# A change to a kernel

A Trainium2 kernel in raw Bass. Each change is traced through the code before it is run; then its result is given, and at the end why.

## The inputs

From the reference program:

~~~python
D_MODEL = 1024
BATCH = 1
SEQ = 256
DEPTH = 2
N_A_LAYERS = (DEPTH + 1) // 2
N_B_LAYERS = DEPTH // 2
DIFF_HEAD_DIM = 64
DIFF_V_DIM = 2 * DIFF_HEAD_DIM
DIFF_HEADS = D_MODEL // DIFF_V_DIM
MOBA_HEAD_DIM = 64
MOBA_HEADS = D_MODEL // MOBA_HEAD_DIM
MOBA_BLOCK = 256
MOBA_TOPK = 3
D_FF = 4 * D_MODEL
REL_BUCKETS = 32
REL_MAX_DIST = 128
REL_HEADS = 2 * DIFF_HEADS
Q_BLOCK = 128
DEEPNORM_ALPHA = (2 * DEPTH) ** 0.25
DEEPNORM_BETA = (8 * DEPTH) ** -0.25
LN_EPS = 1e-5
DEPTH_2 = 1
RET_HEADS = 4
RET_DK = 256
RET_DV = 256
RET_CHUNK = 128
MLA_HEADS = 8
MLA_NOPE = 128
MLA_ROPE = 64
MLA_V = 128
MLA_Q_LORA = 384
MLA_KV_LORA = 256
ATTN_BLOCK = 128
ROPE_THETA = 10000.0
N_GROUPS = 4
EXPERTS_PER_GROUP = 8
TOP_K = 2
D_EXPERT = 256
EPS = 1e-6
RET_QK_W = RET_HEADS * RET_DK
RET_V_W = RET_HEADS * RET_DV
MLA_V_W = MLA_HEADS * MLA_V
SPLITS = [RET_QK_W, RET_QK_W, RET_V_W, RET_V_W, MLA_Q_LORA, MLA_KV_LORA, MLA_ROPE, D_MODEL, D_MODEL]
IN_W = sum(SPLITS)
def setup_inputs(seed=0):
    out = dict(first_inputs(seed))
    for name, value in second_inputs(seed + 1).items():
        if name != "x":
            out[name + "_2"] = value
    return out
def setup_inputs(seed=0):
    import zlib
    import numpy as np
    out = dict(_drawn_inputs(seed))
    spreads = {}
    factors = {'lam_a': 8.0,
     'subln_a': 7.066,
     'b_ada_2': 2.784,
     'norm1_2': 6.261,
     'norm2_2': 4.839,
     'q_norm_2': 8.0,
     'kv_norm_2': 8.0,
     'b_grp_2': 6.046,
     'b_exp_2': 5.93,
     'final_norm_2': 2.834}
    for name, (base, spread) in spreads.items():
        noise = np.random.default_rng([zlib.crc32(name.encode()), seed]).standard_normal(out[name].shape)
        drawn = base * np.exp(spread * noise) if base else spread * noise
        out[name] = __import__('jax').numpy.asarray(drawn.astype(out[name].dtype))
    for name, factor in factors.items():
        out[name] = (out[name] * factor).astype(out[name].dtype)
    return out
~~~

## The kernel

This version passes the check below. Parts that the changes do not touch are left out, as marked.

~~~python
import math
from contextlib import ExitStack
import numpy as np
import concourse.bass as bass
from concourse import mybir
D = 1024
KT = D // 128
SEQ = 256
QT = SEQ // 128
D_FF = 4096
PAIRS = D_FF // 256
RING = 4
HALF = 1024
HIGHS = 4
RUN = 32
GROUPS = 128 // RUN
COPIES = GROUPS + RUN - 1
LOWS = 4
# ... lines 19 to 26 left out
MLA_SCALE = (128 + 64) ** -0.5
# ... lines 28 to 47 left out
B_ATT = [0, 48]
# ... lines 49 to 55 left out
B_GM = 123
B_RO = 127
# ... lines 58 to 64 stand in the diff
    return b < B_UQ or B_UQ + 3 <= b < B_MOE
def slot_of(b):
    return b % RING
def split_index(b):
    return b if b < B_UQ else b - 3
def half_index(b, k):
    return 2 * split_index(b) + k
# ... lines 72 to 75 left out
def program(nc, A):
# ... lines 77 to 79 left out
    with ctx:
# ... lines 81 to 94 left out
        o_tm = sb("o_tm", [128, QT, D])
        big = sb("big", [128, 6144])
# ... lines 97 to 108 left out
        lam_rows = stage[:, 0, 512:768]
# ... lines 110 to 117 left out
        head_ms = sb("head_ms", [128, QT, 8])
# ... lines 119 to 122 left out
        def con(name, rows=128):
            if name in LATE_AT:
                a, b = LATE_AT[name]
                if name == "mask":
                    return late_mask
                return stage[:, :, :].rearrange("p a b -> p (a b)")[:, a:b]
            a, b = CONST_AT[name]
            return consts[0:rows, a:b]
# ... lines 131 to 137 stand in the diff
        x_f = scr[:, 1, 0:1024].rearrange("p (b c n) -> p b c n", b=2, c=4)
        qn_t = big[:, 0:2048].rearrange("p (h t) -> p h t", h=8)
        kn_t = big[:, 2048:4096].rearrange("p (h t) -> p h t", h=8)
        v_mla = big[:, 4096:6144].rearrange("p (q n) -> p q n", q=2)
        ukv = (v_tm[:, :, :].rearrange("p q n -> p (q n)"), big[:, 4096:6144])
        rg = big[:, 0:2048].rearrange("p (q n) -> p q n", q=2)
# ... lines 144 to 187 left out
        def halves_of_tiles():
            return [(slice(4 * half, 4 * half + 4), slice(q * 128, (q + 1) * 128)) for q in range(QT)
# ... lines 190 to 197 stand in the diff
        up_bank, turn_bank, y_bank = pp[:, 0, :], pp[:, 1, :], (tp[:, 0, :], tp[:, 1, :])
        gather_bank = (turn_bank, y_bank[0], y_bank[1], turn_bank)
        def sem(name):
            return ctx.enter_context(nc.semaphore(name))
        w_full = [sem(f"w_full{i}") for i in range(RING)]
        e_full = [sem(f"e_full{i}") for i in range(12)]
        ada_full = [sem(f"ada_full{i}") for i in range(2)]
        S = {n: sem(n) for n in """
# ... lines 206 to 212 stand in the diff
            mla_merged wo_done out_stored out_ready
            r_stat r_rstd r_out lg_ready lg_copied lg_max lg_exp lg_m2 lg_e2 mask_ready pos_ready trips_ready
            sel_ready gsel_ready xe_ready xe_done e_used silu_done hid_done turn_ready turned_done y0_ready y0_done y1_done y0_low y1_low gate_done
            sums_ready final_chain
            """.split()}
# ... lines 218 to 222 left out
        def raw_half(b, k):
            s = ring[:, slot_of(b), :]
            if B_C <= b < B_RQK:
                return s[:, 704 * k:704 * k + 704]
            if is_cols(b):
                return s.rearrange("p (k n) -> p k n", k=8)[:, :, 128 * k:128 * k + 128]
            return s[:, HALF * k:HALF * k + HALF]
# ... lines 230 to 237 left out
        def high_half(b, k):
            return w_hi[:, half_index(b, k) % HIGHS, :]
        def low_half(b, k):
            return w_lo[:, half_index(b, k) % LOWS, :]
        def shaped(dst, raw):
            if len(raw.shape) == 3:
                return dst.rearrange("p (k n) -> p k n", k=raw.shape[1])
            return dst[:, 0:raw.shape[1]]
        @block.sync
        def _(sp):
# ... lines 248 to 257 left out
            def cols(a, n):
# ... lines 259 to 312 left out
            parts = [(w, 2 * pair + e) for pair in range(2) for w in (w1, w3, w2) for e in range(2)]
# ... lines 314 to 341 left out
        def _(pool):
# ... lines 343 to 356 left out
            pool.dma_start(lam_rows, bass.AP(A["lam_a"].tensor, 0, [[0, 128], [1, 256]])).then_inc(S["lam_in"], 16)
            pool.wait_ge(S["bias_copied"], 1)
            pool.dma_start(A["bias_dram"], bias_rows.unsqueeze(1).to_broadcast([16, COPIES, 512]))\
                .then_inc(S["bias_dram"], 16)
            pool.dma_start(brow[0:1, 0:4], A["b_grp_2"]).then_inc(S["small_in"], 16)
            pool.dma_start(brow[0:1, 4:36], A["b_exp_2"]).then_inc(S["small_in"], 16)
            link(pool.memset(mod[:, :], 0.0))
# ... lines 364 to 374 stand in the diff
                    if i >= 2:
                        pool.wait_ge(S["ada_step"], i - 1)
                    pool.dma_start(stage[:, i % 2, :], A["w_ada_2"][0, k * 128:(k + 1) * 128, j * 1024:(j + 1) * 1024])\
                        .then_inc(ada_full[i % 2], 16)
            def rows(src_g, src_b, i):
                pool.dma_start(rows_g, bass.AP(src_g.tensor, i * 1024, [[0, 128], [1, 1024]]))\
# ... lines 381 to 386 stand in the diff
            fetch(0, 26)
            pool.wait_ge(S["h_done"], 2)
            rows(A["ln1_g"], A["ln1_b"], 1)
            pool.wait_ge(S["h_done"], 3)
# ... lines 391 to 397 left out
            pool.wait_ge(S["o_done"], 20)
# ... lines 399 to 409 left out
            pool.wait_ge(S["half_used"], half_index(B_WO + 3, 1) + 1)
            link(pool.tensor_copy(place_t, turned[:, 0:256]))
            pool.tensor_copy(y_lo[:, 0, :], turned).then_inc(S["y0_low"], 1)
            pool.tensor_copy(y_lo[:, 1, :], turned).then_inc(S["y1_low"], 1)
        @block.tensor
        def _(pe):
            groups = [0]
            def transposes(items):
                g = groups[0]
                groups[0] += 1
                if g >= 2:
                    pe.wait_ge(S["tp_done"], g - 1)
                for off, src in items:
                    last = pe.transpose(tp[:, g % 2, off:off + 128], src, ident)
                last.then_inc(S["tp_ready"], 1)
            def tile_to_feature_major(src, q):
                for half in range(2):
                    transposes([(128 * j, src[:, q, (4 * half + j) * 128:(4 * half + j + 1) * 128])
                                for j in range(4)])
            def to_feature_major(src):
                for q in range(QT):
                    tile_to_feature_major(src, q)
            def transposed():
                pe.wait_ge(S["tp_done"], groups[0])
            inputs = [0]
            def input_split():
                if groups[0] - 1 in PLAIN:
                    transposed()
                else:
                    inputs[0] += 4
                    pe.wait_ge(S["x_split"], inputs[0])
            def columns_to_feature_major(src, g):
                transposes([(256 * k + 128 * q, src[:, q, 256 * g + 128 * k:256 * g + 128 * k + 128])
# ... lines 443 to 447 left out
            def half_ready(b, k):
                pe.wait_ge(S["lo_ready"], half_index(b, k) + 1)
# ... lines 450 to 453 left out
            def arrive(b):
                pe.wait_ge(w_full[slot_of(b)], 16 * (b // RING + 1))
            def tokens_out(b, freed=None, by_tile=False, before=lambda i, j: None, cuts=(0, 512, 1024)):
# ... lines 457 to 474 left out
                if by_tile:
# ... lines 476 to 481 left out
                    for j in range(4):
                        last = part(3, j, 1)
                        if j % 2 == 1:
                            last.then_inc(S["half_used"], 1)
            def features_out(b, bank, before=lambda j: None):
                for j in range(4):
# ... lines 488 to 496 left out
                    if k == 1:
                        last.then_inc(S["half_used"], 1)
            def scores(n, c):
                pe.wait_ge(S["q_done"], n // 2 + 1)
                pe.wait_ge(S["k_done"], n // 2 + 1)
                if c == 7:
                    pe.wait_ge(S["nmax_ready"], n)
                elif 2 <= c < 6:
                    pe.wait_ge(S["o_done"], n - 1)
                for m in range(2):
                    p = slice(64 * m, 64 * m + 64)
                    bank = head_bank(c, m)
                    pe.matmul(bank[:, 0:128], q_t[p, c, 0:128], k_t[p, c, 0:128], start=True, stop=True)
                    last = pe.matmul(bank[:, 128:384], q_t[p, c, 128:256], k_t[p, c, :], start=True, stop=True)
                last.then_inc(S["sc_ready"], 1)
            turned_at = {}
            def att_turn(layer, n, c):
                pe.wait_ge(S["attw_ready"], n + 1)
                for m in range(layer + 1):
                    transposes([(128 * j, prob[:, c % 2, m, 128 * j:128 * j + 128]) for j in range(3)])
                turned_at[n] = groups[0]
            def att_out(layer, n, c):
                pe.wait_ge(S["tp_done"], turned_at[n])
                if c == 6:
                    pe.wait_ge(S["nmax_ready"], n + 2)
                elif c == 7:
                    pe.wait_ge(S["o_done"], n)
                maps = (0,) if layer == 0 else (0, 1)
                pe.wait_ge(S["v_done"], layer + 1)
                for m in maps:
                    w = 128 if layer == 0 else 64
                    cols = slice(128 * c + w * m, 128 * c + w * m + w)
                    for q in range(QT):
                        out = head_bank(c, q)[:, 384 + w * m:384 + w * m + w]
                        for kb in range(q + 1):
                            j = 0 if q == 0 else 1 + kb
                            last = pe.matmul(out, prob_t[:, c % 2, m, 128 * j:128 * j + 128], v_tm[:, kb, cols],
                                             start=(kb == 0), stop=(kb == q))
                last.then_inc(S["o_ready"], 1)
            def attention(layer):
                b = B_ATT[layer]
                def vectors(i, j):
                    if layer == 0 and (i, j) == (3, 0):
                        pe.wait_ge(S["vec_in"], 16 * len(VEC))
                        pe.transpose(pp[:, 1, 0:128], vec_rows[:, :], ident).then_inc(S["vec_mm"], 1)
                tokens_out(b, before=vectors)
                pe.wait_ge(S["bias_copied"], 1)
                def queries(i, before=lambda j: None):
                    if layer + i:
                        pe.wait_ge(S["q_done"], 4 * layer + i)
                    features_out(b + 4 + 2 * i, pp[:, 0, :], before=before)
                def keys(i, before=lambda j: None):
                    if layer + i:
                        pe.wait_ge(S["k_done"], 4 * layer + i)
# ... lines 551 to 573 left out
                def heads(g, count):
                    if layer == 0:
                        pe.wait_ge(S["o_scaled"], count)
                    pe.wait_ge(S["o_done"], n + 2 * g + 2)
                    columns_to_feature_major(o_tm, g)
                def out_block(i, tiles, before=lambda j: None):
                    for j in range(4):
                        k, half = divmod(j, 2)
                        before(j)
                        if half == 0:
                            half_ready(b + 12 + i, k)
                        for q in tiles:
                            last = product(acc[:, 2 * q + half, :], x_parts(2 * i + k, slice(q * 128, (q + 1) * 128)),
                                           w_parts(b + 12 + i, k, slice(512 * half, 512 * half + 512)),
                                           start=(i == 0 and k == 0), stop=(i == 3 and k == 1))
                        if half == 1 and 1 in tiles:
                            last.then_inc(S["half_used"], 1)
                    return last
                heads(0, 1)
# ... lines 593 to 615 stand in the diff
            def norm_transposes(i):
                for q in range(QT):
                    pe.wait_ge(S["ln_out"], QT * i + q + 1)
                    for half in range(2):
                        transposes([(128 * j, o_tm[:, q, (4 * half + j) * 128:(4 * half + j + 1) * 128])
                                    for j in range(4)])
                input_split()
            def mlp(layer):
                b = B_MLP[layer]
                def up(v):
                    j = PAIRS * layer + v
                    if v >= 2:
                        pe.wait_ge(S["relu_done"], j - 1)
# ... lines 629 to 635 left out
                def down(v):
                    pe.wait_ge(S["hid_ready"], PAIRS * layer + v + 1)
                    for j in range(4):
# ... lines 639 to 642 left out
                        if j % 2 == 1:
                            last.then_inc(S["half_used"], 1)
# ... lines 645 to 805 left out
            for h in range(4):
                pe.wait_ge(S["st_ready"], h + 1)
                cols = slice(256 * h, 256 * h + 256)
# ... lines 809 to 940 left out
        def _(act):
            groups = [0]
            def copied(dsts, scales=None, shifts=None):
                g = groups[0]
                groups[0] += 1
                act.wait_ge(S["tp_ready"], g + 1)
                off = 0
                for i, dst in enumerate(dsts):
                    n = dst.shape[1] if len(dst.shape) == 2 else dst.shape[1] * dst.shape[2]
                    src = tp[:, g % 2, off:off + n]
                    if len(dst.shape) == 3:
                        src = src.rearrange("p (a b) -> p a b", a=dst.shape[1])
# ... lines 953 to 959 left out
                last.then_inc(S["tp_done"], 1)
            def to_feature_major(dst, scale=None, shift=None, fast=True):
                for q in range(QT):
                    for half in range(2):
                        fs = range(4 * half, 4 * half + 4)
                        if scale is None:
                            copied([dst[:, 4 * half:4 * half + 4, q * 128:(q + 1) * 128]])
                        else:
                            copied([dst[:, f, q * 128:(q + 1) * 128] for f in fs], [scale(f) for f in fs],
# ... lines 969 to 976 stand in the diff
                    plain[0] += 1
                    act.wait_ge(S["tp_ready"], g + 1)
                    dst = x_hi[(slice(None),) + place]
                    src = tp[:, g % 2, :].rearrange("p (a b) -> p a b", a=dst.shape[1])
                    if scale is None:
                        last = act.activation(dst, src, ACT.Copy)
                    else:
                        last = act.activation(dst, src, ACT.Identity, scale=scale)
                    last.then_inc(S["xh_ready"], 1)
            def to_input(scale, shift, halves=(0, 1)):
                for half in halves:
                    n = inputs[0]
                    inputs[0] += 1
                    assert groups[0] == SHIFTED_AT[n // 4] + n % 4
                    if n >= 2:
# ... lines 992 to 1015 stand in the diff
                    for q in range(QT):
                        cols = slice(0, 128) if q == 0 else slice(128, 384)
                        last = act.activation(prob[:, b, m, cols], prob[:, b, m, cols], ACT.Exp,
                                              bias=nmax[:, b, 2 * q + m:2 * q + m + 1],
                                              accum_out=esum[:, b, 2 * q + m:2 * q + m + 1])
                last.then_inc(S["exp_done"], 1)
            def attention(layer):
                b = B_ATT[layer]
                high(b + 2, n=2)
                if layer == 0:
                    act.wait_ge(S["vec_mm"], 1)
                    act.activation(vec[:, :], pp[:, 1, 0:128], ACT.Copy).then_inc(S["vec_done"], 1)
# ... lines 1028 to 1030 left out
                act.activation(v_tm[:, 1, :], acc[:, 2:4, :].rearrange("p a b -> p (a b)"), ACT.Copy)\
                    .then_inc(S["v_done"], 1)
# ... lines 1033 to 1039 left out
                def queries(i):
                    used(b + 4 + 2 * i)
                    act.activation(q_t[:, 2 * i:2 * i + 2, :].rearrange("p a b -> p (a b)"), pp[:, 0, :], ACT.Copy)\
                        .then_inc(S["q_done"], 1)
                def weights_turned(c):
                    for m in range(1 if layer == 0 else 2):
                        copied([prob_t[:, c % 2, m, :]])
# ... lines 1047 to 1058 stand in the diff
                def heads_root(first, last, count):
                    if layer == 0:
                        act.wait_ge(S["osq_ready"], count)
                        act.activation(head_rstd[:, :, first:last], head_ms[:, :, first:last], ACT.Sqrt)\
                            .then_inc(S["osq_rstd"], 1)
                scale = lam_s[:, 1:2] if layer == 0 else None
# ... lines 1065 to 1075 stand in the diff
                    exps(n + 2 * i - 1, 1)
# ... lines 1077 to 1098 stand in the diff
                act.wait_ge(S["ln_stat"], QT * i + q + 1)
                act.activation(rstd[:, q:q + 1], sr[:, q:q + 1], ACT.Sqrt).then_inc(S["ln_rstd"], 1)
# ... lines 1101 to 1110 left out
            def mlp(layer):
                b = B_MLP[layer]
                for v in range(PAIRS):
                    j = PAIRS * layer + v
                    used(b + max(2 * v - 1, 0))
                    if j >= 2:
                        act.wait_ge(S["hid_ready"], j - 1)
                    act.activation(relu[:, v % 2, :], pp[:, v % 2, :], ACT.Relu).then_inc(S["relu_done"], 1)
# ... lines 1119 to 1235 left out
            for q in range(QT):
                last = act.activation(route[:, q, 40:44], route[:, q, 0:4], ACT.Exp, bias=route[:, q, 36:37],
                                      accum_out=route[:, q, 37:38])
# ... lines 1239 to 1251 left out
            with act.Fori(0, steps) as i:
                for pair in range(2):
# ... lines 1254 to 1260 left out
                    act.activation(turned, turn_bank, ACT.Copy).then_inc(S["turned_done"], 1)
# ... lines 1262 to 1279 left out
        def _(dve):
# ... lines 1281 to 1288 left out
            def used(b):
                dve.wait_ge(S["half_used"], half_index(b, 1) + 1)
# ... lines 1291 to 1298 stand in the diff
                    hi, lo = x_hi[(slice(None),) + place], x_lo[(slice(None),) + place]
                    src = tp[:, g % 2, :].rearrange("p (a b) -> p a b", a=hi.shape[1])
                    if scale is None:
                        last = dve.tensor_tensor(lo, src, hi, ALU.subtract)
                    else:
                        last = dve.scalar_tensor_tensor(lo, src, scale, hi, ALU.mult, ALU.subtract)
                    last.then_inc(S["tp_done"], 1)
            def split_input():
                for q in range(QT):
                    for half in range(2):
                        n, g = inputs[0], input_groups[inputs[0]]
                        inputs[0] += 1
                        dve.wait_ge(S["tp_done"], g + 1)
                        at = slice(4 * half, 4 * half + 4), slice(q * 128, (q + 1) * 128)
# ... lines 1313 to 1328 stand in the diff
                    if i == 0:
                        dve.wait_ge(S["c_silu"], 1)
                        dve.wait_ge(S["badd_in"], 16)
                    dve.wait_ge(ada_full[i % 2], 16 * (i // 2 + 1))
                    if i >= 6:
                        dve.wait_ge(S["ada_step"], i - 5)
# ... lines 1335 to 1342 stand in the diff
                lam_init = 0.8 - 0.6 * math.exp(-0.3 * 0)
# ... lines 1344 to 1356 stand in the diff
                dve.tensor_scalar(nmax[:, b, :], nmax[:, b, :], -1.0, None, ALU.mult).then_inc(S["nmax_ready"], 1)
            def attention(layer):
                bl = B_ATT[layer]
                def keys(i):
                    used(bl + 5 + 2 * i)
# ... lines 1362 to 1369 stand in the diff
                    if layer == 1:
                        dve.reciprocal(rsum[:, b, :], esum[:, b, :]).then_inc(S["attw_ready"], 1)
# ... lines 1372 to 1377 left out
                    for q in range(QT):
                        cols = slice(0, 128) if q == 0 else slice(128, 384)
# ... lines 1380 to 1382 left out
                    for q in range(QT):
                        cols = slice(0, 128) if q == 0 else slice(128, 384)
# ... lines 1385 to 1387 left out
                    last.then_inc(S["attw_ready"], 1)
                def out(c):
                    if layer == 0:
                        return
                    b = c % 2
                    dve.wait_ge(S["o_ready"], 8 + c + 1)
                    for q in range(QT):
                        for m in range(2):
                            at = 128 * c + 64 * m
                            last = dve.tensor_scalar(o_tm[:, q, at:at + 64],
                                                     head_bank(c, q)[:, 384 + 64 * m:448 + 64 * m],
                                                     rsum[:, b, 2 * q + m:2 * q + m + 1], None, ALU.mult)
                    last.then_inc(S["o_done"], 1)
                low(bl + 2, n=3)
                if layer == 0:
# ... lines 1403 to 1405 left out
                    dve.tensor_reduce(lam_s[:, 0:2], lam_t[:, :, :], AX.X, ALU.add).then_inc(S["lam_ready"], 1)
                else:
                    gain_rows(2)
                low(bl + 5)
                if layer == 0:
                    mixing()
                low(bl + 6)
                keys(0)
# ... lines 1414 to 1420 stand in the diff
                def heads_scale(first, last, count):
                    if layer == 0:
                        dve.wait_ge(S["osq_rstd"], count)
                        for q in range(QT):
                            o3 = o_tm[:, q, 128 * first:128 * last].rearrange("p (h d) -> p h d", d=128)
                            r = head_rstd[:, q, first:last].unsqueeze(2).to_broadcast([128, last - first, 128])
                            ins = dve.tensor_tensor(o3, o3, r, ALU.mult)
                        ins.then_inc(S["o_scaled"], 1)
# ... lines 1429 to 1440 stand in the diff
                    if i == 3:
                        heads_scale(0, 4, 1)
                    keys(i)
                    if i < 3:
# ... lines 1445 to 1468 stand in the diff
                dve.wait_ge(S["rowsg_in"], 16 * count)
                dve.wait_ge(S["rowsb_in"], 16 * count)
                for q in range(QT):
                    link(dve.tensor_tensor(h_tm[:, q, :], o_tm[:, q, :], rows_g, ALU.mult))
                    last = dve.tensor_tensor(h_tm[:, q, :], h_tm[:, q, :], rows_b, ALU.add)
                    if q == 0:
                        link(last)
                last.then_inc(S["h_done"], 1)
                dve.wait_ge(S["h_done"], count)
# ... lines 1478 to 1489 left out
            def layer_norm(i, b):
                if i:
                    dve.wait_ge(S["h_done"], i)
# ... lines 1493 to 1495 left out
                def normalise(q):
                    dve.wait_ge(S["ln_rstd"], QT * i + q + 1)
# ... lines 1498 to 1582 left out
            def rotate(out1, out2, bank, cos, sin, done, count, tmp):
# ... lines 1584 to 1589 left out
                dve.tensor_tensor(out2, a[:, 1, :], b[:, 0, :], ALU.add).then_inc(done, 1)
                dve.wait_ge(done, count)
# ... lines 1592 to 1611 left out
            def rotate_rqk(i):
# ... lines 1613 to 1615 left out
                rotate(dst[:, 2 * h, :], dst[:, 2 * h + 1, :], pp[:, i % 2, :], con("cos_ret"), con("sin_ret"),
                       S["rk_done" if i % 2 else "rq_done"], h + 1, tmp if i < 2 else tmp_v)
            rotate_rqk(0)
            low(rqk_block(2))
            rotate_rqk(1)
            dve.wait_ge(S["tp_done"], TP_LATENTS)
            rotate(pe_rope[:, 4, :], pe_rope[:, 5, :], pe_rope[:, 4:6, :].rearrange("p a b -> p (a b)"),
                   con("cos_mla"), con("sin_mla"), S["kpe_done"], 1, tmp)
            for a in range(2):
                dve.wait_ge(S["uq_ready"], 4 + a + 1)
                dve.wait_ge(S["uq_done"], 4 + a)
                rotate(pe_rope[:, 2 * a, :], pe_rope[:, 2 * a + 1, :], pp[:, a, :], con("cos_mla"), con("sin_mla"),
                       S["uq_done"], 5 + a, tmp)
            def second(c):
                dve.wait_ge(S["exp_done"], 16 + c + 1)
                dve.reciprocal(rsum[:, c % 2, :], esum[:, c % 2, :]).then_inc(S["attw_ready"], 1)
            def out(c):
                dve.wait_ge(S["o_ready"], 16 + c + 1)
                for q in range(QT):
                    for m in range(2):
                        at = 256 * c + 128 * m
                        last = dve.tensor_scalar(o_mla[:, q, at:at + 128],
                                                 acc[:, 2 * (c % 2) + q, 128 * m:128 * m + 128],
# ... lines 1639 to 1645 stand in the diff
            first(0)
            first(1)
            low(rqk_block(4))
            second(0)
            second(1)
# ... lines 1651 to 1685 left out
            for q in range(QT):
                for h in range(4):
                    j = 4 * q + h
                    cols = slice(256 * h, 256 * h + 256)
# ... lines 1690 to 1701 left out
            for half in range(2):
                for q in range(QT):
                    cols = slice(512 * half, 512 * half + 512)
# ... lines 1705 to 1820 left out
            for r in range(ROUNDS):
                part = plan[:, r * STEPS:(r + 1) * STEPS, :].rearrange("p s (w q e) -> p s w q e", w=2, q=2)
                for q in range(QT):
                    src = posn[:, q, :].rearrange("p (s e) -> p s e", e=4)
# ... lines 1825 to 1934 left out
~~~

## The check

Each version is built for the chip and then run in the instruction-level simulator with its race detector on. The run must end, and the outputs must be finite and agree with the reference within bounds. A version can fail by a data race, a semaphore race, a deadlock, NaN or inf, wrong values, a read of memory that it has not written, or a refusal by the build. The simulator fills memory that was never written with NaN and refuses most reads of bytes that still belong to an earlier tile. The race detector takes semaphore waits and drains, with what follows from them, as order. Queue order serves between TensorE's matmuls and transposes, except in the row-tile case below; on another engine it does not order a compute instruction's write after an earlier compute instruction's read, whatever the distance. It also counts as data races, when nothing orders them, two engines on one PSUM bank and 32-partition quadrant, reads included; two matmuls from different row tiles of one tiling mode into one bank and quadrant; and two Pool instructions in which different Q7 cores both read or both write the same 16 partitions, the cores being counted from each operand's start partition. A wait on an engine's compute instruction covers its earlier compute instructions. Most reads of SBUF or PSUM bytes last written under another tensor's name are refused, padding included.

## Change 1, to the kernel above

~~~diff
--- before.py
+++ after.py
@@ -58,7 +58,7 @@
 B_MO = 131
 B_WO = 135
 B_MOE = 139
-PLAIN = [0, 1, 2, 3, 9, 10, 13, 15, 34, 35, 40, 43] + list(range(64, 76))
+PLAIN = [0, 1, 2, 3, 9, 10, 14, 15, 34, 35, 42, 43] + list(range(64, 76))
 SHIFTED_AT = [16, 20, 44, 48]
 TP_LATENTS = 56
 def is_split(b):
@@ -131,7 +131,7 @@
         ident = con("ident")
         vec_rows = scr[:, 1, 0:128]
         lam_t = scr[:, 1, 128:256].rearrange("p (a d) -> p a d", a=2)
-        bias = big[:, :].rearrange("p (h k) -> p h k", h=16)
+        bias = big[:, 0:4096].rearrange("p (h k) -> p h k", h=16)
         prob = scr[:, 0, :].rearrange("p (b m k) -> p b m k", b=2, m=2)
         prob_t = scr[:, 1, :].rearrange("p (b m k) -> p b m k", b=2, m=2)
         relu = scr[:, 0, 0:1024].rearrange("p (b n) -> p b n", b=2)
@@ -190,8 +190,10 @@
                     for half in range(2)]
         def quarter(g):
             return slice(2 * g, 2 * g + 2), slice(0, SEQ)
+        def head_banks(c):
+            return pp[:, :, :] if c >= 6 else acc[:, 2 * (c % 2):2 * (c % 2) + 2, :]
         def head_bank(c, m):
-            return pp[:, m, :] if c >= 6 else acc[:, 2 * (c % 2) + m, :]
+            return head_banks(c)[:, m, :]
         acc = ctx.enter_context(nc.psum_tensor("acc", [128, 4, 512], f32))
         pp = ctx.enter_context(nc.psum_tensor("pp", [128, 2, 512], f32))
         tp = ctx.enter_context(nc.psum_tensor("tp", [128, 2, 512], f32))
@@ -206,7 +208,7 @@
             w_used half_used hi_ready lo_ready xf_ready x_split xh_ready tile_ready sq_done u_split late_in mask_in consts_in x_in relb_in vec_in lam_in onehot_in rowsg_in rowsb_in small_in badd_in
             relb_set vecrow_set bias_mm bias_copied bias_dram bias_in vec_mm vec_done
             tp_ready tp_done x_ready v_done q_done k_done sc_ready nmax_ready exp_done attw_ready o_ready o_done
-            osq_ready osq_rstd o_scaled ln_stat ln_rstd ln_out h_done up_ready relu_done hid_ready hid_used
+            oms_done osq_ready osq_rstd o_scaled ln_stat ln_rstd ln_out h_done up_ready relu_done hid_ready hid_used
             dve_chain act_chain pool_chain lam_ready lam_exp lam_done c_silu ada_step ada_done mod_mm mod_done modc_done acc_taken
             lat_copied lat_stat lat_rstd lat_done rq_done rk_done uqr_in ukv_in ukv_used kpe_done uq_ready uq_done pe_done vmla_done
             rv_done sret_ready st_ready y_ready y_done hn_stat hn_rstd rg_done gr_done yret_ready ret_merged gm_done
@@ -364,11 +366,9 @@
             pool.dma_start(mod[0:1, :], A["b_ada_2"]).then_inc(S["badd_in"], 16)
             pool.wait_ge(S["bias_dram"], 16)
             t = A["bias_dram"].tensor
-            for cols, at in ((slice(128, 384), 127), (slice(0, 128), 255)):
-                for a in range(GROUPS):
-                    src = bass.AP(t, at + (512 - RUN) * a,
-                                  [[512 - 1, RUN], [COPIES * 512, 16], [1, cols.stop - cols.start]])
-                    pool.dma_start(bias[RUN * a:RUN * a + RUN, :, cols], src).then_inc(S["bias_in"], 16)
+            for a in range(GROUPS):
+                src = bass.AP(t, 127 + (512 - RUN) * a, [[512 - 1, RUN], [COPIES * 512, 16], [1, 256]])
+                pool.dma_start(bias[RUN * a:RUN * a + RUN, :, :], src).then_inc(S["bias_in"], 16)
             def fetch(start, end):
                 for i in range(start, end):
                     k, j = divmod(i, 6)
@@ -381,6 +381,7 @@
                     .then_inc(S["rowsg_in"], 16)
                 pool.dma_start(rows_b, bass.AP(src_b.tensor, i * 1024, [[0, 128], [1, 1024]]))\
                     .then_inc(S["rowsb_in"], 16)
+            pool.wait_ge(S["q_done"], 3)
             rows(A["ln1_g"], A["ln1_b"], 0)
             pool.wait_ge(S["h_done"], 1)
             rows(A["ln2_g"], A["ln2_b"], 0)
@@ -593,23 +594,23 @@
                 heads(1, 1)
                 split = groups[0]
                 att_out(layer, n + 4, 4)
+                att_turn(layer, n + 5, 5)
                 scores(n + 6, 6)
                 pe.wait_ge(S["tp_done"], split)
                 pe.wait_ge(S["o_done"], n + 5)
                 out_block(0, [0])
-                att_turn(layer, n + 5, 5)
+                scores(n + 7, 7)
+                att_out(layer, n + 5, 5)
                 out_block(1, [0])
-                att_out(layer, n + 5, 5)
+                att_turn(layer, n + 6, 6)
                 pe.wait_ge(S["o_done"], n + 6)
-                out_block(0, [1], lambda j: scores(n + 7, 7) if j == 2 else None)
-                out_block(1, [1])
-                att_turn(layer, n + 6, 6)
-                heads(2, 2)
+                out_block(0, [1])
+                att_out(layer, n + 6, 6)
+                att_turn(layer, n + 7, 7)
+                out_block(1, [1], lambda j: heads(2, 2) if j == 2 else None)
+                att_out(layer, n + 7, 7)
                 input_split()
-                out_block(2, [0, 1], lambda j: att_out(layer, n + 6, 6) if j == 2 else None)
-                att_turn(layer, n + 7, 7)
-                att_out(layer, n + 7, 7)
-                heads(3, 3)
+                out_block(2, [0, 1], lambda j: heads(3, 3) if j == 3 else None)
                 input_split()
                 out_block(3, [0]).then_inc(S["tile_ready"], 1)
                 out_block(3, [1])
@@ -969,8 +970,9 @@
                                    None if shift is None else [shift(f) for f in fs])
             inputs = [0]
             plain = [0]
-            def to_input_plain(scale=None, parts=None):
-                for place in (halves_of_tiles() if parts is None else map(quarter, parts)):
+            def to_input_plain(scale=None, parts=None, count=4):
+                at = plain[0] % 4
+                for place in (halves_of_tiles()[at:at + count] if parts is None else map(quarter, parts)):
                     g = groups[0]
                     groups[0] += 1
                     assert g == PLAIN[plain[0]]
@@ -992,24 +994,30 @@
                         act.wait_ge(S["x_split"], n - 1)
                     fs = range(4 * half, 4 * half + 4)
                     copied([x_f[:, n % 2, f % 4, :] for f in fs], [scale(f) for f in fs], [shift(f) for f in fs])
+            def high_part(b, k):
+                if k == 0:
+                    act.wait_ge(w_full[slot_of(b)], 16 * (b // RING + 1))
+                x = half_index(b, k)
+                if x >= HIGHS:
+                    act.wait_ge(S["half_used"], x - HIGHS + 1)
+                raw = raw_half(b, k)
+                act.activation(shaped(high_half(b, k), raw), raw, ACT.Copy).then_inc(S["hi_ready"], 1)
             def high(b, n=1):
                 for bb in range(b, b + n):
-                    act.wait_ge(w_full[slot_of(bb)], 16 * (bb // RING + 1))
                     for k in range(2):
-                        x = half_index(bb, k)
-                        if x >= HIGHS:
-                            act.wait_ge(S["half_used"], x - HIGHS + 1)
-                        raw = raw_half(bb, k)
-                        act.activation(shaped(high_half(bb, k), raw), raw, ACT.Copy).then_inc(S["hi_ready"], 1)
+                        high_part(bb, k)
             def column(name, i=0):
                 at = VEC[name][0] + i
                 return vec[:, at:at + 1]
             def used(b):
                 act.wait_ge(S["half_used"], half_index(b, 1) + 1)
-            to_input_plain()
+            to_input_plain(count=2)
+            high_part(B_ATT[0], 0)
+            to_input_plain(count=2)
+            high_part(B_ATT[0], 1)
             act.wait_ge(S["bias_mm"], 1)
             act.activation(bias_rows, pp[0:16, 0, :], ACT.Copy).then_inc(S["bias_copied"], 1)
-            high(B_ATT[0], n=2)
+            high(B_ATT[0] + 1)
             def exps(n, b):
                 act.wait_ge(S["nmax_ready"], n + 1)
                 for m in range(2):
@@ -1047,12 +1055,16 @@
                 def out(c):
                     if layer == 0:
                         act.wait_ge(S["o_ready"], c + 1)
-                        banks = pp if c >= 6 else acc[:, 2 * (c % 2):2 * (c % 2) + 2, :]
+                        act.activation(o_tm[:, :, 128 * c:128 * c + 128], head_banks(c)[:, :, 384:512], ACT.Copy)\
+                            .then_inc(S["o_done"], 1)
+                def squares(c):
+                    if layer == 0:
+                        act.wait_ge(S["o_done"], c + 1)
                         for q in range(QT):
-                            act.activation(lam_rows[:, 128 * q:128 * q + 128], banks[:, q, 384:512], ACT.Square,
-                                           accum_out=head_ms[:, q, c:c + 1])
-                        act.activation(o_tm[:, :, 128 * c:128 * c + 128], banks[:, :, 384:512], ACT.Copy)\
-                            .then_inc(S["o_done"], 1)
+                            last = act.activation(lam_rows[:, 128 * q:128 * q + 128],
+                                                  o_tm[:, q, 128 * c:128 * c + 128], ACT.Square,
+                                                  accum_out=head_ms[:, q, c:c + 1])
+                        last.then_inc(S["oms_done"], 1)
                 n = 8 * layer
                 queries(0)
                 high(b + 6, n=2)
@@ -1065,11 +1077,13 @@
                 for i in range(1, 4):
                     if i >= 2:
                         weights_turned(2 * i - 3)
+                    exps(n + 2 * i - 2, 0)
                     queries(i)
                     if i >= 2:
                         out(2 * i - 3)
-                    exps(n + 2 * i - 2, 0)
                     high(b + 6 + 2 * i)
+                    if i >= 2:
+                        squares(2 * i - 3)
                     if i == 3:
                         heads_root(0, 4, 1)
                     weights_turned(2 * i - 2)
@@ -1077,22 +1091,27 @@
                     if i < 3:
                         out(2 * i - 2)
                         high(b + 7 + 2 * i)
+                        squares(2 * i - 2)
                 to_input_plain(scale, range(2))
                 out(4)
                 high(b + 13)
+                squares(4)
                 weights_turned(5)
+                exps(n + 6, 0)
                 out(5)
-                exps(n + 6, 0)
+                squares(5)
+                weights_turned(6)
+                exps(n + 7, 1)
                 heads_root(4, 6, 2)
+                out(6)
+                squares(6)
+                weights_turned(7)
                 high(b + 14)
-                weights_turned(6)
                 to_input_plain(scale, [2])
-                exps(n + 7, 1)
-                out(6)
+                out(7)
+                squares(7)
+                heads_root(6, 8, 3)
                 high(b + 15)
-                weights_turned(7)
-                out(7)
-                heads_root(6, 8, 3)
                 to_input_plain(scale, [3])
                 high(B_MLP[layer])
             def norm_root(i, q):
@@ -1291,8 +1310,9 @@
             inputs = [0]
             input_groups = [g + i for g in SHIFTED_AT for i in range(4)]
             plain = [0]
-            def split_plain(scale=None, parts=None):
-                for place in (halves_of_tiles() if parts is None else map(quarter, parts)):
+            def split_plain(scale=None, parts=None, count=4):
+                at = plain[0] % 4
+                for place in (halves_of_tiles()[at:at + count] if parts is None else map(quarter, parts)):
                     g = PLAIN[plain[0]]
                     plain[0] += 1
                     dve.wait_ge(S["xh_ready"], plain[0])
@@ -1313,16 +1333,18 @@
                         link(dve.tensor_copy(x_hi[:, at[0], at[1]], x_f[:, n % 2, :, :]))
                         dve.tensor_tensor(x_lo[:, at[0], at[1]], x_f[:, n % 2, :, :], x_hi[:, at[0], at[1]],
                                           ALU.subtract).then_inc(S["x_split"], 1)
+            def low_part(b, k):
+                x = half_index(b, k)
+                dve.wait_ge(S["hi_ready"], x + 1)
+                if x >= LOWS:
+                    dve.wait_ge(S["half_used"], x - LOWS + 1)
+                raw = raw_half(b, k)
+                dve.tensor_tensor(shaped(low_half(b, k), raw), raw, shaped(high_half(b, k), raw),
+                                  ALU.subtract).then_inc(S["lo_ready"], 1)
             def low(b, n=1):
                 for bb in range(b, b + n):
                     for k in range(2):
-                        x = half_index(bb, k)
-                        dve.wait_ge(S["hi_ready"], x + 1)
-                        if x >= LOWS:
-                            dve.wait_ge(S["half_used"], x - LOWS + 1)
-                        raw = raw_half(bb, k)
-                        dve.tensor_tensor(shaped(low_half(bb, k), raw), raw, shaped(high_half(bb, k), raw),
-                                          ALU.subtract).then_inc(S["lo_ready"], 1)
+                        low_part(bb, k)
             def ada(start, end):
                 for i in range(start, end):
                     k, j = divmod(i, 6)
@@ -1335,8 +1357,11 @@
                     part = mod[:, j * 1024:(j + 1) * 1024]
                     dve.scalar_tensor_tensor(part, stage[:, i % 2, :], act_c[:, k:k + 1], part, ALU.mult, ALU.add)\
                         .then_inc(S["ada_done" if i == 47 else "ada_step"], 1)
-            split_plain()
-            low(B_ATT[0], n=2)
+            split_plain(count=2)
+            low_part(B_ATT[0], 0)
+            split_plain(count=2)
+            low_part(B_ATT[0], 1)
+            low(B_ATT[0] + 1)
             def mixing():
                 dve.wait_ge(S["lam_exp"], 1)
                 link(dve.tensor_tensor(lam_s[:, 0:1], lam_s[:, 3:4], lam_s[:, 2:3], ALU.subtract))
@@ -1344,13 +1369,12 @@
                 link(dve.tensor_scalar(lam_s[:, 0:1], lam_s[:, 0:1], -lam_init, None, ALU.add))
                 dve.wait_ge(S["vec_done"], 1)
                 link(dve.tensor_scalar(lam_s[:, 1:2], column("subln_a"), 1.0 - lam_init, None, ALU.mult))
-            def soft_first(k, b, bias_of, scale, bank_of):
+            def soft_first(k, b, pieces, scale):
                 dve.wait_ge(S["sc_ready"], k + 1)
                 if k >= 2:
                     dve.wait_ge(S["o_ready"], k - 1)
-                for m in range(2):
-                    last = dve.scalar_tensor_tensor(prob[:, b, m, :], bank_of(m)[:, 0:384], scale, bias_of(m),
-                                                    ALU.mult, ALU.add)
+                for cols, banks, added in pieces:
+                    last = dve.scalar_tensor_tensor(prob[:, b, :, cols], banks, scale, added, ALU.mult, ALU.add)
                 link(last)
                 dve.tensor_reduce(nmax[:, b, 0:2], prob[:, b, :, 0:128], AX.X, ALU.max)
                 link(dve.tensor_reduce(nmax[:, b, 2:4], prob[:, b, :, 128:384], AX.X, ALU.max))
@@ -1362,8 +1386,10 @@
                     dve.tensor_copy(k_t[:, 2 * i:2 * i + 2, :].rearrange("p a b -> p (a b)"), pp[:, 1, :])\
                         .then_inc(S["k_done"], 1)
                 def first(c):
-                    soft_first(8 * layer + c, c % 2, lambda m: bias[:, 2 * c + m, :], 0.125,
-                               lambda m: head_bank(c, m))
+                    banks, b2 = head_banks(c), bias[:, 2 * c:2 * c + 2, :]
+                    soft_first(8 * layer + c, c % 2,
+                               ((slice(0, 128), banks[:, :, 0:128], b2[:, :, 128:256]),
+                                (slice(128, 384), banks[:, :, 128:384], b2)), 0.125)
                 def second(c):
                     b = c % 2
                     dve.wait_ge(S["exp_done"], 8 * layer + c + 1)
@@ -1414,7 +1440,7 @@
                 low(bl + 7)
                 def heads_stat(first, last):
                     if layer == 0:
-                        dve.wait_ge(S["o_done"], last)
+                        dve.wait_ge(S["oms_done"], last)
                         ms = head_ms[:, :, first:last]
                         link(dve.tensor_scalar(ms, ms, 1.0 / 128, LN_EPS, ALU.mult, ALU.add))
                         dve.reciprocal(ms, ms).then_inc(S["osq_ready"], 1)
@@ -1429,12 +1455,12 @@
                 scale = lam_s[:, 1:2] if layer == 0 else None
                 for i in range(1, 4):
                     if layer == 0 and i == 1:
-                        dve.wait_ge(S["bias_in"], 16 * 2 * GROUPS)
+                        dve.wait_ge(S["bias_in"], 16 * GROUPS)
                     first(2 * i - 2)
                     if i >= 2:
                         out(2 * i - 3)
+                    second(2 * i - 2)
                     low(bl + 6 + 2 * i)
-                    second(2 * i - 2)
                     if i == 3:
                         heads_stat(0, 4)
                     first(2 * i - 1)
@@ -1445,24 +1471,24 @@
                         out(2 * i - 2)
                         second(2 * i - 1)
                         low(bl + 7 + 2 * i)
+                second(5)
                 split_plain(scale, range(2))
                 out(4)
-                second(5)
+                first(6)
                 low(bl + 13)
-                first(6)
                 out(5)
+                second(6)
+                first(7)
                 heads_stat(4, 6)
-                second(6)
+                second(7)
+                out(6)
                 heads_scale(4, 6, 2)
                 low(bl + 14)
                 split_plain(scale, [2])
-                first(7)
-                out(6)
-                low(bl + 15)
-                second(7)
                 out(7)
                 heads_stat(6, 8)
                 heads_scale(6, 8, 3)
+                low(bl + 15)
                 split_plain(scale, [3])
                 low(B_MLP[layer])
             def gain_rows(count):
@@ -1639,7 +1665,9 @@
                                                  rsum[:, c % 2, 2 * q + m:2 * q + m + 1], None, ALU.mult)
                 last.then_inc(S["o_done"], 1)
             def first(c):
-                soft_first(16 + c, c % 2, lambda m: con("mask"), MLA_SCALE, lambda m: acc[:, 2 * (c % 2) + m, :])
+                banks = acc[:, 2 * (c % 2):2 * (c % 2) + 2, 0:384]
+                soft_first(16 + c, c % 2, ((slice(0, 384), banks,
+                                            con("mask").unsqueeze(1).to_broadcast([128, 2, 384])),), MLA_SCALE)
             low(rqk_block(3))
             rotate_rqk(2)
             dve.wait_ge(S["mask_in"], 16)
~~~

### Trace

1. Hunks in order:
- `PLAIN`: 9, 10, 13, 15 and 40 become 9, 10, 14, 15 and 42.
- `bias` shrinks to `big[:, 0:4096]`, shape [128,16,256]. `head_banks` returns both banks of a head.
- New semaphore `oms_done`. The bias load is one pass of 4 DMAs. Pool waits `q_done` 3 before `rows`.
- PE tail: `att_turn(5)` moves above `wait_ge(tp_done, split)`; `scores(7)`, the turns of 6 and 7 and `heads(2)`, `heads(3)` also move.
- ACT and DVE: start split into `count=2` and `high_part`/`low_part`; `squares` separate from `out`; tail reordered.
- `soft_first` works on both maps at once; MLA broadcasts the mask.

2. Does `PLAIN` match the transpose count? Layer 0: start 0-3, turns of heads 0-4 are 4-8, `heads(0)`, `heads(1)` are 9, 10, turns 5, 6, 7 are 11, 12, 13, and `heads(2)`, `heads(3)` are 14, 15. Layer 1 has two groups a turn from 24: heads 0-4 take 24-33, then 34, 35, turns 36-41, then 42, 43. ACT's order (`weights_turned(5)`, 6, 7, then parts [2], [3]) agrees, so its assert holds.

3. Start: `at = plain[0] % 4` is 0, then 2, so the slices are tiles [0:2] and [2:4]. Later calls by parts take four per layer, so `plain[0]` is 12 before the last twelve. The part order 0, 1 of block 0 keeps `hi_ready` and `lo_ready` in half-index order on both engines.

4. Bias: the old columns 0:128 came from offset 255 = 127 + 128. The new first piece reads `b2[:, :, 128:256]`, the same values; the second reads all 256 columns for 128:384. The wait drops to 16·GROUPS for 4 DMAs, a full count. Each DVE instruction has one PSUM tensor (`banks`) and one SBUF tensor, which is legal.

5. `squares(c)` reads `o_tm` after `wait_ge(S["o_done"], c + 1)` and writes into `lam_rows`. `heads_stat` now waits `oms_done`, and `heads_scale` follows through `osq_rstd`. `fetch` into `stage` follows `h_done` 1, which is after those squares.

6. Do the tails deadlock? DVE `first(6)` needs `scores(6)` and `o_ready` 5, both issued before PE stops at o_done 5. `second(6)` needs `exps(6)`, after turn 5, whose `attw_ready` came from `second(5)`. `first(7)` needs `scores(7)`, after `out_block(0,[0])`, and `o_ready` 6, from `att_out(5)`; block 13's low halves are already queued before it. ACT `high(b + 14)` wants `half_used` 25 and 26 in layer 0, given by `out_block(0,[1])`. `high(b + 15)` wants 27 and 28, given by `out_block(1,[1])`, itself fed by `heads_scale(4,6)`. No cycle shows.

7. PSUM of heads 6 and 7 in `pp`: `scores(7)` waits `nmax_ready` n for head 6's reads; `att_out(6)` waits `nmax_ready` n + 2 for head 7's; `att_out(7)` waits `o_done`. `out_block` tile 0 uses acc banks 0, 1 after o_done 5; tile 1 uses 2, 3 after o_done 6. Those accesses are ordered.

8. Now `tp_done`. Two engines raise it: ACT in `copied`, DVE in `split_plain`. A wait for a count therefore means "the first N groups" only if no later group's increment can be counted before one of theirs. ACT then DVE is ordered: DVE waits `xh_ready`, which ACT raises after its earlier copies. DVE then ACT needs something on PE or ACT. In the old text PE waited `tp_done` ≥ 11 before issuing group 11, so DVE's increment for group 10 preceded ACT's for group 11. The moved `att_turn(layer, n + 5, 5)` takes that away.

9. Layer 0: after `heads(1, 1)`, `split` = 11. PE issues group 11, whose own wait is `tp_done` ≥ g − 1 = 10, so groups 0-9. Then it reaches `pe.wait_ge(S["tp_done"], split)`, 11. Outstanding are DVE's increment for group 10 and ACT's for group 11. Is ACT held behind DVE? Before `weights_turned(5)` ACT waits `o_ready` 5 (PE), `w_full`, `half_used` 23 and 24 (blocks up to 11), its own o_done, and `tp_ready` 12. That last follows `attw_ready` 6, which `second(5)` raises before `split_plain`, and `tp_done` 10, group 9. None follows group 10's `tensor_tensor` or `scalar_tensor_tensor`. The count 11 can be reached by either increment.

10. Does that spoil data in layer 0? `out_block(0,[0])` reads quarter 0, written by group 9, already covered by the wait for 10. `out_block(1,[0])` waits `lo_ready` for block 13, which DVE raises after the split. Those reads are covered, but the wait itself remains ambiguous.

11. Layer 1: `split` = 36. `att_turn(5)` issues groups 36 and 37. Group 37 waits `tp_done` ≥ 36, meant as groups 0-35, and writes bank 37 % 2 = 1, the bank of plain group 35. ACT's copy of 36 and DVE's split of 35 are again unordered: layer 1's ACT `out` does nothing and `high(b + 13)` waits only for older halves. If 36 counts first, PE may write bank 1 while DVE still reads group 35. That engine pair on one bank is a collision by the Trainium skill's PSUM page.

12. Other mixtures: `att_out(5)` waits 12 in layer 0, needing all twelve. Groups 13 to 14 go ACT to DVE, ordered by `xh_ready`; `input_split` waits 15 before group 15 is issued, then 16. Only the turn of head 5 crosses from DVE to ACT unprotected.

13. Forecast: the first fault met is the layer 0 wait `tp_done` ≥ 11, which either DVE's group 10 or ACT's group 11 can satisfy: a semaphore race. The layer 1 bank reuse follows from it later. In likely timing DVE goes first, so values would probably come out right; a pass would require the detector to accept that order.

Verdict before the run: it fails with a semaphore race (chance of passing: 12 in 100).

### Result

The version failed with a semaphore race.

~~~text
SemaphoreRace: PE (I-1266) waits for semaphore $149 tp_done >= 11, which can be met by DVE (I-8369) (incremented it to 11) and also by Activation (I-6933) (incremented it to 12): on hardware the wait may pass after either.
~~~

## Trying a fix

Steps 8, 9 and 11 found it: I-1266 is the wait for `split` = 11, I-8369 is DVE's count for group 10, and I-6933 is Activation's for group 11. The wait must pass before the turn of head 5 is issued, which closes layer 1's bank reuse too.

~~~diff
--- before.py
+++ after.py
@@ -595,7 +595,7 @@
                 split = groups[0]
                 att_out(layer, n + 4, 4)
-                att_turn(layer, n + 5, 5)
                 scores(n + 6, 6)
                 pe.wait_ge(S["tp_done"], split)
+                att_turn(layer, n + 5, 5)
                 pe.wait_ge(S["o_done"], n + 5)
                 out_block(0, [0])
~~~

Activation's count for group 11, or 36 in layer 1, now follows the PE wait, so only DVE can complete it. The wait needs no later PE work: `second(5)` and the split of parts 0 and 1 precede `first(6)` on DVE. The turn still precedes `out_block(0, [0])`. The later turn-to-plain crossing is ordered by `xh_ready`. The remaining risk is a second fault among the reordered tails or left-out lines. Chance of passing: 85 in 100.

The patched version passed the check.

The run confirms that the new order in the tail of `attention` passes in both layers; it was not made on a chip. The patch cures the fault: PE waits for `split` before it issues the turn of head 5, so ACT cannot yet raise the awaited value. It gives up the overlap of that turn with DVE's split of the last plain group; the turn still precedes `out_block(0, [0])`. The printed tail shows no other place to mend.

## Why change 1 failed

The rule that decides the case is the message's: a wait for at least a count is ambiguous when either of two unordered increments can meet it. It would be safe if the increment that it does not count came after the wait, or after the increments that it counts.

Before change 1 the first of these held. PE waited for `split` and only then issued the turn of head 5, so ACT's increment for that turn came after the wait.

In layer 1 the failing version could let group 37 write the bank that DVE still reads for group 35, a collision by the Trainium skill's PSUM page. No run reached that, and whether a chip's timing reaches it is unclear.

The trace in hindsight. Steps 8 and 9 decided it, and the message bears out their value, waiter and two incrementers. It shows DVE's increment first and ACT's second, the order that step 13 thought likely. The fault of step 11 was not run on its own; the patched version lacks it by the code, since PE waits for 36 before it issues group 36. Step 12's claim holds for the printed tail, while the start turns and the later sections lie partly in left-out lines. The patched version keeps the rest of the reordered tail and passes, which supports step 6's finding of no cycle.

To carry over. When an instruction group is issued ahead of a wait on a running count that two engines raise, check whether the new group's increment can reach the awaited value before the other engine's earlier one. Issuing the group after the wait removes the ambiguity; so does ordering its increment after the other engine's earlier one, or a separate count per engine, with each wait recounted.
